# A change to a kernel

A Trainium2 kernel in raw Bass for eight cores. Each change is traced through the code before it is run; then its result is given, and at the end why.

## The inputs

From the reference program:

~~~python
D_MODEL = 2048
BATCH = 2
SEQ = 8192
DEPTH = 1
HEAD_DIM = 128
BLOCK = 128
EPS = 1e-6
DIL_PATTERNS = ((128, 1), (512, 4), (2048, 16))
N_GROUPS = len(DIL_PATTERNS)
A_HEADS_PER_GROUP = 8
A_HEADS = N_GROUPS * A_HEADS_PER_GROUP
A_WIDTH = A_HEADS * HEAD_DIM
A_OUT = A_HEADS_PER_GROUP * HEAD_DIM
B_Q_HEADS = 16
B_KV_HEADS = 2
B_GROUP = B_Q_HEADS // B_KV_HEADS
B_WINDOW = 128
B_Q_WIDTH = B_Q_HEADS * HEAD_DIM
B_KV_WIDTH = B_KV_HEADS * HEAD_DIM
D_FF = 4 * D_MODEL
N_ATTN_HEADS = B_Q_HEADS + A_HEADS
OFF_QA = 0
OFF_KA = OFF_QA + A_WIDTH
OFF_VA = OFF_KA + A_WIDTH
OFF_QB = OFF_VA + A_WIDTH
OFF_KB = OFF_QB + B_Q_WIDTH
OFF_VB = OFF_KB + B_KV_WIDTH
OFF_GA = OFF_VB + B_KV_WIDTH
OFF_GB = OFF_GA + D_MODEL
IN_COLS = OFF_GB + D_MODEL
kernel_name = "hybrid_dilated_swa_sink_gated_block"
def setup_inputs(seed: int = 0) -> dict:
    key = jax.random.key(seed)
    ks = jax.random.split(key, 15)
    f32 = jnp.float32
    def w(k, shape, fan_in):
        return jax.random.normal(k, shape, f32) * (fan_in ** -0.5)
    def gain(k, shape):
        return 1.0 + 0.1 * jax.random.normal(k, shape, f32)
    return {
        "x": jax.random.normal(ks[0], (BATCH, SEQ, D_MODEL), f32),
        "norm1_g": gain(ks[1], (DEPTH, D_MODEL)),
        "w_in": w(ks[2], (DEPTH, D_MODEL, IN_COLS), D_MODEL),
        "q_norm_a": gain(ks[3], (DEPTH, HEAD_DIM)),
        "k_norm_a": gain(ks[4], (DEPTH, HEAD_DIM)),
        "q_norm_b": gain(ks[5], (DEPTH, HEAD_DIM)),
        "k_norm_b": gain(ks[6], (DEPTH, HEAD_DIM)),
        "sinks_b": 0.5 * jax.random.normal(ks[7], (DEPTH, B_Q_HEADS), f32),
        "w_branch_a": w(ks[8], (DEPTH, A_OUT, D_MODEL), A_OUT),
        "w_branch_b": w(ks[9], (DEPTH, B_Q_WIDTH, D_MODEL), B_Q_WIDTH),
        "w_out": w(ks[10], (DEPTH, D_MODEL, D_MODEL), D_MODEL),
        "norm2_g": gain(ks[11], (DEPTH, D_MODEL)),
        "w_ff1": w(ks[12], (DEPTH, D_MODEL, D_FF), D_MODEL),
        "w_ff2": w(ks[13], (DEPTH, D_FF, D_MODEL), D_FF),
    }
~~~

## The kernel

This version passes the check below. Parts that the changes do not touch are left out, as marked.

~~~python
import math
from contextlib import ExitStack
from dataclasses import dataclass
import numpy as np
import ml_dtypes
import concourse.bass as bass
import concourse.mybir as mybir
from concourse.bass_utils import run_bass_kernel_spmd
F32 = mybir.dt.float32
BF16 = mybir.dt.bfloat16
AF = mybir.ActivationFunctionType
ALU = mybir.AluOpType
D = 2048
NCH = 16
TOWN = 2048
# ... lines 16 to 34 left out
GB = Grp("b", 1, 128, 2)
# ... lines 36 to 56 left out
    for kind, i in jobs:
# ... lines 58 to 63 left out
    def at(self, name, shape, dtype, off):
        nbytes = int(np.prod(shape[1:])) * (4 if dtype == F32 else 2)
        assert off % 32 == 0 and self.base + off + nbytes <= self.limit, (name, off, nbytes)
        self.n += 1
        return self.nc.alloc_sbuf_tensor_at(f"{name}_{self.n}", list(shape), dtype, offset=self.base + off)
# ... lines 69 to 75 left out
        self.eng, self.seen = eng, {}
    def wait_ge(self, sem, value):
        if self.seen.get(sem.name, 0) < value:
            self.seen[sem.name] = value
            self.eng.wait_ge(sem, value)
# ... lines 81 to 122 left out
class Plan:
# ... lines 124 to 127 left out
        self.nv = self.nva = self.nvd = self.nf = self.ng = self.nsum = self.main = 0
# ... lines 129 to 143 left out
    def add(self, kind, **kw):
        it = Item(kind, **kw)
        self.order.append(it)
        return it
# ... lines 148 to 173 left out
    def values(self, g, blk, pieces, ncols, col0, bank, t0=0, halo_copy=False):
        self.nv += 1
        s = (self.nv - 1) % self.stages
        it = Item("val", n=self.nv, g=g, i=blk, pieces=pieces, ncols=ncols, col0=col0, bank=bank, t0=t0,
                  halo_copy=halo_copy, bank_free=self.bank_free[bank], stage=s, stage_use=self.stage_uses[s])
# ... lines 179 to 188 left out
    def proj(self, piece, t0, n, dst, halo_copy=False, **kw):
        self.nf += 1
        b = self.main_bank()
        it = Item("proj", n=self.nf, pieces=(piece,), t0=t0, ncols=n, bank=b, bank_free=self.bank_free[b],
                  job=dst, halo_copy=halo_copy, **kw)
# ... lines 194 to 198 left out
    def gate(self, i, piece):
# ... lines 200 to 203 left out
        it = Item("gate", n=self.ng, i=i // 4, j=i % 4, pieces=(piece,), bank=b, bank_free=self.bank_free[b],
                  stage=s, stage_use=self.z_uses[s])
# ... lines 206 to 219 left out
        it.stage, it.stage_use, it.pieces = s, self.o_uses[s], (idx,)
        self.o_uses[s] += 1
        self.o_stored[idx].append((s, 16 * self.o_uses[s]))
    def add_pv(self, st):
        g, h, _, is_b, slot, _ = UNITS[st // 4]
        it = self.add("pv", i=st // 4, j=st % 4, n=st)
# ... lines 226 to 234 left out
    def norm_stage(self):
# ... lines 236 to 238 left out
        vb = 0
# ... lines 240 to 287 left out
    def v_slab(self, g, pieces, ncols, col0):
        for blk in range(g.nblk):
            r, jb = divmod(blk, g.nb)
            t0 = g.start + g.d * 128 * jb + r
# ... lines 292 to 332 left out
    def attention_stage(self):
# ... lines 334 to 356 left out
        for kind, i in plan:
            job(kind, i)
        fin = []
        for st in range(STEPS):
            u, f = divmod(st, 4)
            self.add("scores", i=u, j=f, n=st)
            row, ng = per_step[st]
# ... lines 364 to 367 left out
            if st > 0:
                fin += self.add_pv(st - 1)
            if fin:
                self.add_fin(*fin.pop(0))
            if f == 1 and u >= 1:
                if u + 1 < NU:
                    self.add("prep", i=u + 1)
                g, h, _, is_b, _, bj = UNITS[u - 1]
                if not is_b and h < 7:
                    self.add("kload", g=g, i=h + 1, n=u)
                    self.add("vload", g=g, i=h + 1, n=u)
                elif is_b and bj == 7:
                    self.add("kload", g=GB, i=1, n=u)
# ... lines 381 to 386 stand in the diff
        self.add("oload")
        self.flush()
        self.z_slots = 6
        for i in range(NG - TAIL, NG):
            if i == NG - 8:
                self.add("tload")
# ... lines 393 to 399 left out
B11, B21, B22, T1, T2, T3, T4 = range(7)
PRODUCT = {"P1": (0, "A11", B11, True), "P2": (0, "A12", B21, False), "P6": (1, "S2", T2, True),
           "P7": (1, "A21", T3, False), "P4": (1, "A22", T4, False), "P5": (2, "S1", T1, True),
           "P3": (2, "S4", B22, False)}
BRANCH = {"a11": (6, "Wa0", 0), "a12": (7, "Wa0", 1), "a21": (6, "Wa1", 0), "a22": (7, "Wa1", 1)}
QUARTER = {"11": (0, 0), "12": (0, 1), "21": (1, 0), "22": (1, 1)}
# ... lines 406 to 418 left out
class Tail:
    def __init__(self, plan):
        self.quads = []
        nd = ne = nu = na = ncb = 0
        for p in range(2):
            stages = [("D", 0), ("E", 0)] + [(k, s) for s in range(4) for k in "UY"]
            for kind, s in stages:
                src = 80 * p + 8 if kind == "U" else len(self.quads) - 8
# ... lines 427 to 467 left out
    def products(self, q):
# ... lines 469 to 471 left out
        if q.kind == "D":
            rest = ["P6", "P5", "a11", "a12", "P7", "P2", "a21", "a22", "P3", "P4"]
        else:
            rest = ["P6", "P5", "P2", "P7", "P3"] + (["P4"] if q.i == 159 else [])
        return names + [(q.i, x) for x in rest]
def area_of(n):
    return (n + 6) % 8
SLOPES = alibi_slopes()
UNITS = []
# ... lines 481 to 494 left out
    for st in range(STEPS):
# ... lines 496 to 505 left out
def build_program():
    nc = bass.Bass("TRN2", target_bir_lowering=False, dynamic_dma_scratch_size=4096)
    def dram(name, shape, dt, kind):
        return nc.dram_tensor(name, list(shape), dt, kind=kind).ap()
    xe = dram("xe", [TEXT, D], F32, "ExternalInput")
    w_in = dram("w_in", [NPIECE, 128, 2048], F32, "ExternalInput")
    norm1_g = dram("norm1_g", [1, D], F32, "ExternalInput")
    g2_in = dram("g2t", [128, NCH], F32, "ExternalInput")
    gvec_in = dram("gvec", [128, 4], F32, "ExternalInput")
    sinks_in = dram("sinks", [1, 16], F32, "ExternalInput")
    w_ba = dram("w_ba", [8, 2, 128, 1024], F32, "ExternalInput")
    w_bb = dram("w_bb", [8, 4, 128, 1024], F32, "ExternalInput")
    w_out = dram("w_out", [8, 4, 128, 1024], F32, "ExternalInput")
    w_ff1 = dram("w_ff1", [32, 4, 128, 1024], F32, "ExternalInput")
    w_ff2 = dram("w_ff2", [32, 4, 128, 1024], F32, "ExternalInput")
    xT_in = dram("xT", [NCH, 128, TOWN], F32, "ExternalInput")
    ident_in = dram("ident", [128, 128], BF16, "ExternalInput")
    rtab_in = dram("rtab", [128, 5, 128], F32, "ExternalInput")
    out = dram("out", [NCH, 128, TOWN], F32, "ExternalOutput")
    ks = {g.name: dram("ks_" + g.name, [g.nheads, 128, g.ktot], BF16, "Internal") for g in AGRPS + [GB]}
# ... lines 526 to 532 stand in the diff
    tail = Tail(plan)
    quads = tail.quads
    psum = [nc.alloc_psum_tensor(f"bank{i}", [128, 512], F32) for i in range(8)]
    CB = 4224
    carea = Area(nc, CB, CB + 1216)
    ident = carea.at("ident", [128, 128], BF16, 0)
# ... lines 539 to 544 left out
    st = [carea.at(f"st{i}", [128, 4], F32, 768 + 32 * i) for i in range(3)]
    A = Area(nc, CB + 1216, 229344)
    W0, OWN, HAL = 0, 32768, 98304
    RX = HAL + 65536
# ... lines 549 to 571 left out
    Dacc = A.at("Dacc", [128, TOWN], F32, off + 8192)
# ... lines 573 to 575 left out
    Qt = [A.at(f"Qt{i}", [128, TOWN], BF16, RX + 4096 * i) for i in range(3)]
    ost = [A.at(f"ost{i}", [128, 512], BF16, (RX + 12288 + 1024 * i) if i < 3 else (W0 + 28672 + 1024 * (i - 3)))
# ... lines 578 to 585 left out
    s1 = [A.at(f"s1{i}", [128, 512], F32, W0 + 24576 + 2048 * i) for i in range(2)]
    t16 = A.at("t16", [128, 512], F32, W0 + 28672)
    U = A.at("U", [128, 7, 8, 512], BF16, OWN)
    t15 = A.at("t15", [128, 512], F32, OWN + 57344)
    r2b = A.at("r2b", [128, 1024], F32, OWN + 59392)
    x12 = [A.at(f"x12{i}", [128, 512], BF16, OWN + 63488 + 1024 * i) for i in range(2)]
# ... lines 592 to 609 stand in the diff
    sems(*[f"kin_{g.name}" for g in AGRPS + [GB]], *[f"vin_{g.name}" for g in AGRPS + [GB]])
    sems("ones", "x_sq", "x_ln", "x_rstd", "x_norm", "x_tr", "x_tc0", "x_tc1", "hb", "gvs", "esx")
    sems("v_mm", "v_act", "v_dve", "f_mm", "f_sq", "f_sum", "f_ln", "f_rb", "f_out", "g_mm", "g_act", "g_dve")
    sems("e_c", "e_p", "s_mm", "p_exp", "p_t", "p_s", "pv_mm", "ps_mm", "r_ln", "r_rec", "o_b", "o_a0", "d_copy",
# ... lines 614 to 620 stand in the diff
            e.wait_ge(S[ev[0]], ev[1])
    def weight(p):
        return w[plan.slots.of[p]]
    def weight_in(e, p):
        e.wait_ge(S[f"w_in{plan.slots.of[p]}"], 16 * plan.slots.use[p])
    def hsl(c, t0, n):
        return hH[:, c, t0:t0 + n] if t0 < TOWN else hO[:, c, t0 - TOWN:t0 - TOWN + n]
# ... lines 628 to 631 left out
    def step_free(st, names, bank):
        if st == 0:
            return plan.attn_free[bank]
        kind, n = STEP_N[st - 1]
# ... lines 636 to 661 left out
        for src in (a, b):
# ... lines 663 to 667 left out
        eng.tensor_tensor(out=wblock(q, name)[:], in0=wblock(q, a)[:], in1=wblock(q, b)[:], op=op).then_inc(S["wsum"], 1)
# ... lines 669 to 684 left out
        eng.tensor_tensor(out=H[:, o, :, :], in0=H[:, a, :, :], in1=H[:, b, :, :],
                          op=ALU.subtract).then_inc(S["ocomb"], 1)
# ... lines 687 to 709 left out
    def pe_program(eng):
        e = Q(eng)
        e.wait_ge(S["ones"], 1)
        for it in order:
# ... lines 714 to 811 left out
        def bank_ready(q, r):
# ... lines 813 to 817 left out
            if o.kind == "D":
                e.wait_ge(S[("m_gb", "m_c", "m_c")[r]], (4 * o.kd + 2, 3 * o.kd + 3, 3 * o.kd + 2)[r])
            elif o.kind == "U":
                e.wait_ge(S[("u_relu", "uc", "uc")[r]], 3 * o.ku + (1, 3, 2)[r])
            else:
                e.wait_ge(S[("acc11", "acc21", "acc12")[r]], o.ka + 1)
        def product(q, name):
# ... lines 825 to 828 left out
            else:
                e.wait_ge(S["wsum"], 4 * q.i + {"S1": 1, "S2": 2, "A21": 3, "S4": 4}[wname])
# ... lines 831 to 834 left out
            elif name == "P7":
                e.wait_ge(S["t16"], q.i + 1)
            elif name == "P3":
                e.wait_ge(S["t15"], q.i + 1)
            elif q.kind == "D":
                e.wait_ge(S["m_c"], 3 * q.kd + 1)
            elif q.kind == "U":
                e.wait_ge(S["uc"], 3 * q.ku + 1)
            else:
                e.wait_ge(S["acc22"], q.ka + 1)
            src = U if q.kind in "EY" else H
            for c in range(8):
                operand_in(e, q, op, c)
                mm = eng.matmul(psum[3 * (q.i % 2) + r][:, :], lhsT=wblock(q, wname)[:, 128 * c:128 * c + 128],
                                rhs=src[:, op, c, :], start=first and c == 0, stop=c == 7,
                                skip_group_check=not first)
            mm.then_inc(S["prod"], 1)
# ... lines 852 to 869 stand in the diff
                if name in BRANCH:
                    branch(quads[i], name)
                else:
                    product(quads[i], name)
                if q.kind == "U" and q.s == 0 and q.n == 1 and name == "P5":
                    for t in range(2):
                        e.wait_ge(S["hl_lo"], 2 * q.p + t + 1)
                        e.wait_ge(S["m_ga"], 4 * (8 * q.p + 8))
                        eng.matmul(psum[6 + t][:, :], lhsT=ones[:], rhs=hl[t][0], start=True, stop=False)
                        eng.matmul(psum[6 + t][:, :], lhsT=ones[:], rhs=hl[t][1], start=False,
                                   stop=True).then_inc(S["n2_sum"], 1)
    def act_program(eng):
        e = Q(eng)
        nb_b = 0
        for it in order:
            k, n = it.kind, it.n
            if k == "norm":
# ... lines 887 to 893 left out
                eng.activation(out=xs[s][:], in_=xt[t][:], func=AF.Square,
                               accum_out=st[t][:, 0:1]).then_inc(S["x_sq"], 1)
# ... lines 896 to 899 left out
                eng.activation(out=st[t][:, 2:3], in_=st[t][:, 1:2], func=AF.Exp,
                               scale=-0.5).then_inc(S["x_rstd"], 1)
            elif k == "tr" and it.j == 0:
                j = it.i
                e.wait_ge(S["x_tr"], 2 * j + 1)
                h, t0 = (hH, 128 * j) if j < 16 else (hO, 128 * j - TOWN)
# ... lines 906 to 908 left out
            elif k == "val" and it.stage % 2 == 0:
                e.wait_ge(S["v_mm"], n)
                e.wait_ge(S[f"v_out{it.stage}"], 16 * it.stage_use)
                if it.stage >= 4:
                    after(e, plan.halo_free)
                eng.copy(out=vst[it.stage][:, 0:it.ncols], in_=psum[it.bank][:, 0:it.ncols]).then_inc(S["v_act"], 1)
# ... lines 915 to 939 left out
            elif k == "prep":
                u = it.i
                g, _, a, is_b = UNITS[u][:4]
# ... lines 943 to 953 left out
                else:
                    eng.activation(out=Ep[s][:, 128:512].rearrange("p (a b) -> p a b", a=3),
                                   in_=custom_ap(rtab, 128 * pidx, [[0, 3], [1, 128]]), func=AF.Exp,
                                   scale=a).then_inc(S["e_p"], 1)
            elif k == "scores":
                for role in range(2):
                    e.wait_ge(S["s_mm"], 2 * n + role + 1)
# ... lines 961 to 965 left out
                    eng.activation(out=Pexp[n % 2][:, 512 * role:512 * role + 512], in_=psum[4 + role][:, :],
                                   func=AF.Exp).then_inc(S["p_exp"], 1)
            elif k == "pv":
                u, f = it.i, it.j
                g, h, _, is_b, _, bj = UNITS[u]
                if is_b:
# ... lines 972 to 981 left out
                    eng.activation(out=r[:], in_=r[:], func=AF.Exp, scale=-1.0).then_inc(S["r_rec"], 1)
# ... lines 983 to 987 left out
            elif k == "fin":
# ... lines 989 to 991 left out
                eng.activation(out=d, in_=d, func=AF.Ln).then_inc(S["n_ln"], 1)
                e.wait_ge(S["n_ln"], 4 * h + c + 1)
                eng.activation(out=d, in_=d, func=AF.Exp, scale=-1.0).then_inc(S["n_rec"], 1)
        def snapshot(q):
            if q.i >= 2:
                o = quads[q.i - 2]
                if o.kind == "D":
                    e.wait_ge(S["m_gb"], 4 * o.kd + 4)
                elif o.kind == "U":
                    e.wait_ge(S["u_act"], 3 * o.ku + 3)
                else:
                    e.wait_ge(S["t16"], o.i + 1)
                    e.wait_ge(S["t15"], o.i + 1)
                    e.wait_ge(S["acc_t"], 3 * o.ka + 3)
# ... lines 1006 to 1009 left out
        def sigmoids(kd):
            p, n = divmod(kd, 8)
            e.wait_ge(S[f"gt_in{kd % 2}"], 32 * (kd // 2 + 1))
            for j in range(2):
                g = gt[p][kd % 2][:, j, :, :]
# ... lines 1015 to 1021 stand in the diff
            if x == "12":
                dst = x12[q.kc % 2][:]
                e.wait_ge(S["comb"], 4 * (q.kc - 2) + 2)
            else:
                dst = H[:, {"11": B11, "22": B22, "21": B21}[x], q.n, :]
# ... lines 1027 to 1032 stand in the diff
                else:
                    e.wait_ge(S["g_mm"], NG)
                sq_ = r2b[:, 512 * t:512 * t + 512]
            else:
                m = nsqacc(q, y)
                sq_ = rt[m % 2][:]
                if m - 2 > 30 * q.p:
# ... lines 1040 to 1046 stand in the diff
                    e.wait_ge(S["ps_mm"], STEPS)
            eng.activation(out=sq_, in_=a, func=AF.Square).then_inc(S["sqe"], 1)
        def up(q, x):
            y = ("11", "22", "21").index(x)
            operand_free(e, q)
            if x == "11":
                prod_done(e, q.i, "P2")
                src, dst = psum[3 * (q.i % 2)][:, :], rt[0][:]
                e.wait_ge(S["sqacc"], 30 * (q.p + 1))
                e.wait_ge(S["u_act"], 3 * q.ku)
            else:
                src = dst = t15[:] if x == "22" else s1[q.i % 2][:]
                e.wait_ge(S["uc"], 3 * q.ku + y + 1)
            if q.s == 0 and q.n in (4, 5):
                e.wait_ge(S["n2_sum"], 2 * q.p + 2)
            eng.activation(out=dst, in_=src, func=AF.Relu).then_inc(S["u_relu"], 1)
            e.wait_ge(S["u_relu"], 3 * q.ku + y + 1)
            eng.activation(out=U[:, (B11, B22, B21)[y], q.n, :], in_=dst, func=AF.Square).then_inc(S["u_act"], 1)
        def norm_factors(p):
            for t in range(2):
                r = r2b[:, 512 * t:512 * t + 512]
                e.wait_ge(S["n2_sum"], 2 * p + t + 1)
# ... lines 1069 to 1079 stand in the diff
            if q.kind == "D" and q.n < 7:
                sigmoids(q.kd + 1)
            elif q.kind == "Y" and q.s == 3 and q.n == 7 and q.p == 0:
                sigmoids(8)
# ... lines 1084 to 1094 stand in the diff
                up(q, "11")
                up(q, "22")
    def gate_stage_free(e, job):
        e.wait_ge(S[f"z_out{job.stage}"], 16 * job.stage_use)
        if job.stage_use == 0 and job.stage < 2:
            for s in (2 * job.stage, 2 * job.stage + 1):
# ... lines 1101 to 1104 left out
    def dve_program(eng):
# ... lines 1106 to 1108 left out
        for it in order:
            k, n = it.kind, it.n
            if k == "norm":
                j = it.i
                e.wait_ge(S["x_rstd"], j + 1)
                e.wait_ge(S["c_g1"], 16)
                eng.scalar_tensor_tensor(out=xs[j % 2][:], in0=xt[j % 3][:], scalar=st[j % 3][:, 2:3], in1=g1b[:],
                                         op0=ALU.mult, op1=ALU.mult).then_inc(S["x_norm"], 1)
            elif k == "tr" and it.j == 1:
                j = it.i
                e.wait_ge(S["x_tr"], 2 * j + 2)
                h, t0 = (hH, 128 * j) if j < 16 else (hO, 128 * j - TOWN)
# ... lines 1121 to 1123 left out
            elif k == "val" and it.stage % 2 == 1:
                e.wait_ge(S["v_mm"], n)
                e.wait_ge(S[f"v_out{it.stage}"], 16 * it.stage_use)
# ... lines 1127 to 1130 left out
            elif k == "hcopy":
# ... lines 1132 to 1134 left out
                eng.tensor_copy(out=hB[:], in_=hH[:, :, TOWN - 128:TOWN]).then_inc(S["hb"], 1)
            elif k == "gvs":
                e.wait_ge(S["c_gvec"], 16)
                eng.tensor_scalar(out=gvs[:], in0=gvec[:], scalar1=math.sqrt(128.0), scalar2=None,
                                  op0=ALU.mult).then_inc(S["gvs"], 1)
            elif k == "ep":
                job = it.job
                nn, r = job.ncols, rb[(n - 1) % 3][:, 0:job.ncols]
                src = psum[job.bank][:, 0:nn]
                e.wait_ge(S["f_rb"], n)
                if job.job[0] == "k":
                    _, g, s, t = job.job
# ... lines 1147 to 1149 left out
                    dst, gcol = perm(kst[s], g.d, g.L, t, nn), gvec[:, 3:4] if g is GB else gvec[:, 1:2]
                else:
                    _, g, u, t = job.job
# ... lines 1153 to 1158 left out
                    dst, gcol = perm(Qt[u % 3], g.d, g.Lq, t, nn), gvs[:, 2:3] if g is GB else gvs[:, 0:1]
                if g.d > 1:
                    src = src.rearrange("p (u r) -> p u r", r=g.d)
# ... lines 1162 to 1169 left out
            elif k == "scores":
# ... lines 1171 to 1179 left out
                for role, em in ((0, e_prev), (1, e_cur)):
                    o = PT[p][:, 512 * role:512 * role + 512]
                    i0 = Pexp[p][:, 512 * role:512 * role + 512]
                    if len(em.ap) > 2:
                        o = o.rearrange("p (a b) -> p a b", a=4)
                        i0 = i0.rearrange("p (a b) -> p a b", a=4)
# ... lines 1186 to 1199 left out
            elif k == "pv":
                u, f = it.i, it.j
                g, h, _, is_b, _, _ = UNITS[u]
                cs = slice(512 * f, 512 * f + 512)
                if is_b:
# ... lines 1205 to 1208 left out
                    eng.tensor_tensor(out=ost[it.stage][:], in0=psum[6][:, :], in1=rec[n % 2][:],
                                      op=ALU.mult).then_inc(S["o_b"], 1)
# ... lines 1211 to 1235 left out
            elif k == "fin":
# ... lines 1237 to 1241 left out
                eng.tensor_tensor(out=ost[it.stage][:], in0=Oacc[:, cs], in1=Dacc[:, cs],
                                  op=ALU.mult).then_inc(S["o_fin"], 1)
# ... lines 1244 to 1246 left out
            elif k == "tsum":
                for x in range(4):
                    weight_sum(e, eng, quads[0], x)
        def bank(q, r):
            return psum[3 * (q.i % 2) + r][:, :]
        def kept_sums(q, x):
            e.wait_ge(S["snap"], q.i + 1)
            prod_done(e, q.i, "P6" if x == "t16" else "P5")
            if q.i == 0:
                if x == "t16":
                    for z in range(NOST):
# ... lines 1258 to 1265 stand in the diff
            buf = H if q.kind == "E" else U
            n = 4 * q.kc + x
            f = x12[q.kc % 2][:]
            if x == 0:
                if q.kind == "E":
                    e.wait_ge(S["h2"], 4 * q.ke + 3)
                elif q.kind == "U":
                    e.wait_ge(S["u12"], q.ku + 1)
                    e.wait_ge(S["u_act"], 3 * q.ku + 1)
                else:
                    e.wait_ge(S["m_add"], 4 * q.kd + 3)
                operand_free(e, q)
                o, a, b = T1, f, buf[:, B11, q.n, :]
            elif x == 1:
                if q.kind == "U":
                    e.wait_ge(S["u_act"], 3 * q.ku + 2)
                o, a, b = T3, buf[:, B22, q.n, :], f
            elif x == 2:
                e.wait_ge(S["comb"], 4 * q.kc + 1)
                o, a, b = T2, buf[:, B22, q.n, :], buf[:, T1, q.n, :]
            else:
                if q.kind == "E":
# ... lines 1288 to 1295 stand in the diff
                o, a, b = T4, buf[:, B21, q.n, :], buf[:, T2, q.n, :]
            eng.tensor_tensor(out=buf[:, o, q.n, :], in0=a, in1=b, op=ALU.subtract).then_inc(S["comb"], 1)
        def next_sum(q, x):
            if q.i + 1 < nquad:
                weight_sum(e, eng, quads[q.i + 1], x)
        def merge_quad(q):
            p, kd = q.p, q.kd
            g = gt[p][kd % 2]
            def gate(j, x):
                o, t = QUARTER[x]
                return g[:, j, o, 512 * t:512 * t + 512]
            def branch_a(x):
                b, _, _ = BRANCH["a" + x]
                prod_done(e, q.i, "a" + x)
                e.wait_ge(S["sig"], 2 * kd + 2)
                eng.tensor_tensor(out=gate(0, x), in0=psum[b][:, :], in1=gate(0, x), op=ALU.mult).then_inc(S["m_ga"], 1)
            def gate_b(x, src):
                e.wait_ge(S["sig"], 2 * kd + 2)
                eng.tensor_tensor(out=gate(1, x), in0=src, in1=gate(1, x), op=ALU.mult).then_inc(S["m_gb"], 1)
            def merged(x, dst):
                eng.tensor_tensor(out=dst, in0=gate(0, x), in1=gate(1, x), op=ALU.add).then_inc(S["m_add"], 1)
# ... lines 1317 to 1323 left out
            e.wait_ge(S["t15"], q.i + 1)
            eng.tensor_tensor(out=t15[:], in0=bank(q, 1), in1=t15[:], op=ALU.add).then_inc(S["m_c"], 1)
            e.wait_ge(S["m_c"], 3 * kd + 1)
# ... lines 1327 to 1331 left out
            e.wait_ge(S["m_ga"], 4 * kd + 1)
            e.wait_ge(S["m_gb"], 4 * kd + 2)
# ... lines 1334 to 1337 left out
            e.wait_ge(S["m_ga"], 4 * kd + 4)
            merged("22", U[:, B22, q.n, :])
            prod_done(e, q.i, "P3")
            e.wait_ge(S["t16"], q.i + 1)
            eng.tensor_tensor(out=t16[:], in0=bank(q, 2), in1=t16[:], op=ALU.add).then_inc(S["m_c"], 1)
            e.wait_ge(S["m_c"], 3 * kd + 2)
            gate_b("12", t16[:])
            e.wait_ge(S["m_gb"], 4 * kd + 3)
            merged("12", x12[q.kc % 2][:])
            combine(q, 0)
            combine(q, 1)
            combine(q, 2)
            prod_done(e, q.i, "P4")
            eng.tensor_tensor(out=s1[q.i % 2][:], in0=bank(q, 1), in1=s1[q.i % 2][:], op=ALU.add).then_inc(S["m_c"], 1)
            e.wait_ge(S["m_c"], 3 * kd + 3)
            gate_b("21", s1[q.i % 2][:])
            e.wait_ge(S["m_gb"], 4 * kd + 4)
            merged("21", U[:, B21, q.n, :])
            combine(q, 3)
        def acc_of(q, x):
            o, t = QUARTER[x]
            return acc[area_of(q.n)][:, o, 512 * t:512 * t + 512]
        def acc_ready(q):
# ... lines 1361 to 1367 stand in the diff
            acc_ready(q)
            for x, t, done in (("22", t15, "t15"), ("12", t16, "t16"), ("21", s1[q.i % 2], "t16")):
                e.wait_ge(S[done], q.i + 1)
                if q.kind == "Y" and q.s:
                    e.wait_ge(S["acc" + x], q.ka - 7)
                a = acc_of(q, x)
                eng.tensor_tensor(out=a, in0=a, in1=t[:], op=ALU.add).then_inc(S["acc_t"], 1)
        def acc_sum(q, x):
            name, r, kept = {"11": ("P2", 0, 0), "22": ("P7", 1, 1), "12": ("P3", 2, 2), "21": ("P4", 1, 3)}[x]
            prod_done(e, q.i, name)
            e.wait_ge(S["acc_t"], 3 * q.ka + kept)
            a = acc_of(q, x)
            eng.tensor_tensor(out=a, in0=bank(q, r), in1=a, op=ALU.add).then_inc(S["acc" + x], 1)
# ... lines 1381 to 1384 left out
        def split_squares(p):
            for t in range(2):
                sq_ = r2b[:, 512 * t:512 * t + 512]
                hi, lo = hl[t]
                e.wait_ge(S["sqacc"], 30 * p + 30)
                prod_done(e, quads[80 * p + 15].i, "P4")
                eng.tensor_copy(out=hi, in_=sq_).then_inc(S["hl_hi"], 1)
                e.wait_ge(S["hl_hi"], 2 * p + t + 1)
                eng.tensor_tensor(out=lo, in0=sq_, in1=hi, op=ALU.subtract).then_inc(S["hl_lo"], 1)
        for q in quads:
            if q.kind == "D":
                if q.i:
                    acc_sum(quads[q.i - 1], "21") if quads[q.i - 1].kind == "Y" else None
                merge_quad(q)
                continue
            prev = quads[q.i - 1]
            if prev.kind in "EY":
# ... lines 1402 to 1411 stand in the diff
                next_sum(q, x)
            if q.kind == "U":
                prod_done(e, q.i, "P7")
                e.wait_ge(S["t15"], q.i + 1)
                eng.tensor_tensor(out=t15[:], in0=bank(q, 1), in1=t15[:], op=ALU.add).then_inc(S["uc"], 1)
                next_sum(q, 3)
                prod_done(e, q.i, "P3")
                e.wait_ge(S["t16"], q.i + 1)
                eng.tensor_tensor(out=t16[:], in0=bank(q, 2), in1=t16[:], op=ALU.add).then_inc(S["uc"], 1)
# ... lines 1421 to 1428 stand in the diff
                acc_sum(q, "11")
# ... lines 1430 to 1439 stand in the diff
        e.wait_ge(S[f"o_out{it.stage}"], 16 * it.stage_use)
        if it.stage_use == 0 and it.stage >= 3:
            after(e, plan.slot7_done)
    def sp_program(eng):
        e = Q(eng)
        nb_b = nfin = 0
# ... lines 1446 to 1449 left out
        eng.dma_start(out=ident[:], in_=ident_in[:, :]).then_inc(S["c_id"], 16)
        for it in order:
            k, n = it.kind, it.n
            if k == "consts":
                xload(0)
                eng.dma_start(out=g1b[:], in_=norm1_g.partition_broadcast(128)).then_inc(S["c_g1"], 16)
                xload(1)
                xload(2)
            elif k == "consts2":
                eng.dma_start(out=gvec[:], in_=gvec_in[:, :]).then_inc(S["c_gvec"], 16)
                eng.dma_start(out=esink[:], in_=sinks_in.partition_broadcast(128)).then_inc(S["c_sink"], 16)
                eng.dma_start(out=g2[:], in_=g2_in[:, :]).then_inc(S["c_g2"], 16)
                eng.dma_start(out=rtab[:], in_=rtab_in[:, :, :]).then_inc(S["c_rtab"], 16)
            elif k == "norm" and it.i + 3 < 32:
                xload(it.i + 3)
            elif k == "val":
                h0, nh, s = it.col0 // 128, it.ncols // 128, it.stage
                if it.g is GA2:
                    dst = vn["a2"][h0:h0 + nh, 128 * it.i:128 * it.i + 128, :].rearrange("h p c -> p h c")
                else:
                    dst = vn[it.g.name][h0:h0 + nh, :, it.i, :].rearrange("h p c -> p h c")
# ... lines 1471 to 1473 left out
            elif k == "kstore":
                e.wait_ge(S["f_out"], n)
                eng.dma_start(out=ks[it.g.name][it.i], in_=kst[it.stage][:, 0:it.g.ktot]
                              ).then_inc(S[f"k_out{it.stage}"], 16)
            elif k == "kload":
                s, v = plan.k_stored[it.g.name, it.i]
                e.wait_ge(S[f"k_out{s}"], v)
                if n:
                    e.wait_ge(S["s_mm"], 8 * n)
# ... lines 1483 to 1485 left out
            elif k == "vload":
# ... lines 1487 to 1493 left out
                if it.g is GA2:
                    for jb in range(2):
                        src = vn["a2"][it.i, TOWN * jb:TOWN * jb + TOWN, :].rearrange("(p r) c -> p r c", r=16)
                        eng.dma_start(out=Vt["a2"][:, 16 * jb:16 * jb + 16, :], in_=src).then_inc(sem, 16)
                else:
                    eng.dma_start(out=Vt[it.g.name][:, :, :], in_=vn[it.g.name][it.i]).then_inc(sem, 16)
            elif k == "pv" and UNITS[it.i][3]:
                nb_b += 1
                e.wait_ge(S["o_b"], nb_b)
                out_store(eng, it)
            elif k == "fin":
                nfin += 1
# ... lines 1506 to 1520 stand in the diff
                eng.dma_start(out=gt[p][kd % 2][:, j, :, :],
                              in_=gz[16 * j + n:16 * j + n + 9:8, :, 1024 * p:1024 * p + 1024].rearrange(
                                  "h p t -> p h t")).then_inc(S[f"gt_in{kd % 2}"], 16)
        def residual_in(p, n):
            eng.dma_start(out=acc[area_of(n)][:, :, :],
                          in_=xT_in[n:n + 9:8, :, 1024 * p:1024 * p + 1024].rearrange("h p t -> p h t")
                          ).then_inc(S[f"xr_in{area_of(n)}"], 16)
        def store(p, n, o, t, count):
            eng.dma_start(out=out[n + 8 * o, :, 1024 * p + 512 * t:1024 * p + 512 * (t + count)],
                          in_=acc[area_of(n)][:, o, 512 * t:512 * (t + count)]).then_inc(S[f"y_out{area_of(n)}"], 16)
        e.wait_ge(S["s_mm"], 2 * STEPS)
# ... lines 1532 to 1541 left out
        for p in range(2):
# ... lines 1543 to 1566 left out
            if p:
                for n in (6, 7):
                    e.wait_ge(S[f"y_out{area_of(n)}"], 48)
                    residual_in(p, n)
            else:
                prod_done(e, quads[71].i, "P4")
                heads_in(1)
            for n in range(8):
                r = 32 * p + 4 * n
                if n:
                    e.wait_ge(S["rmul"], r)
                    store(p, n - 1, 1, 0, 1)
                e.wait_ge(S["rmul"], r + 2)
# ... lines 1580 to 1603 stand in the diff
        def wload(p, s, freed):
            after(e, freed)
            eng.dma_start(out=w[s][:], in_=w_in[p]).then_inc(S[f"w_in{s}"], 16)
# ... lines 1607 to 1616 stand in the diff
            if q.n == 0 and y < 2:
                return
            m = nsqacc(q, y)
            t = QUARTER[x][1]
            dst = r2b[:, 512 * t:512 * t + 512]
            e.wait_ge(S["sqe"], 4 * q.ke + y + 1)
# ... lines 1623 to 1647 stand in the diff
            elif it.kind == "gate2":
                job = it.job
                e.wait_ge(S["g_dve" if job.stage % 2 else "g_act"], job.evict_n)
                eng.dma_start(out=gz[job.i, :, 512 * job.j:512 * job.j + 512], in_=zst[job.stage][:]
                              ).then_inc(S[f"z_out{job.stage}"], 16)
        for name in tail.blocks(quads[1]):
            block_load(quads[1], name)
        nv = 0
        for q in quads:
            prev = quads[q.i - 1]
            if q.i and prev.kind == "E":
                add_squares(prev, "21")
            elif q.i and prev.kind == "Y" and prev.s == 3:
# ... lines 1661 to 1674 stand in the diff
            elif q.kind == "Y" and q.s == 3:
                for x in ("11", "22", "12"):
                    scale_down(q, x)
        scale_down(quads[-1], "21")
    with nc.Block() as block:
        @block.sync
        def _(e):
            sp_program(e)
        @block.gpsimd
        def _(e):
            pool_program(e)
        @block.scalar
        def _(e):
            act_program(e)
        @block.vector
        def _(e):
            dve_program(e)
        @block.tensor
        def _(e):
# ... lines 1694 to 1711 left out
    for kind, i in c_order()[0]:
# ... lines 1713 to 1716 left out
    for i, (kind, c0, c) in enumerate(piece_columns()):
# ... lines 1718 to 1779 left out
~~~

## The check

Each version is built for the chip and then run in the instruction-level simulator with its race detector on. The run must end, and the outputs must be finite and agree with the reference within bounds. A version can fail by a data race, a semaphore race, a deadlock, NaN or inf, wrong values, a read of memory that it has not written, or a refusal by the build. The simulator fills memory that was never written with NaN and refuses most reads of bytes that still belong to an earlier tile. The race detector takes semaphore waits and drains, with what follows from them, as order. Queue order serves between TensorE's matmuls and transposes, except in the row-tile case below; on another engine it does not order a compute instruction's write after an earlier compute instruction's read, whatever the distance. It also counts as data races, when nothing orders them, two engines on one PSUM bank and 32-partition quadrant, reads included; two matmuls from different row tiles of one tiling mode into one bank and quadrant; and two Pool instructions in which different Q7 cores both read or both write the same 16 partitions, the cores being counted from each operand's start partition. A wait on an engine's compute instruction covers its earlier compute instructions. Most reads of SBUF or PSUM bytes last written under another tensor's name are refused, padding included.

## Change 1, to the kernel above

~~~diff
--- before.py
+++ after.py
@@ -381,6 +381,8 @@
                     self.add("vload", g=GB, i=1, n=u)
             for kind, i in ng:
                 job(kind, i)
+            if st % 4 == 3:
+                self.add("cache", i=st // 4, n=st)
         self.add_pv(STEPS - 1)
         for h, c in fin:
             self.add_fin(h, c)
@@ -526,7 +528,9 @@
     vn = {g.name: dram("vn_" + g.name, [g.nheads, 128, g.nblk, 128], BF16, "Internal") for g in (GA0, GA1, GB)}
     vn["a2"] = dram("vn_a2", [8, TEXT, 128], BF16, "Internal")
     gz = dram("gz", [32, 128, TOWN], F32, "Internal")
-    oTd = dram("oTd", [24, 128, TOWN], BF16, "Internal")
+    oTd = dram("oTd", [4, 3, 128, 8, 512], BF16, "Internal")
+    wdc = dram("wdc", [8, 6, 128, 1024], BF16, "Internal")
+    wec = dram("wec", [8, 4, 128, 1024], BF16, "Internal")
     plan = Plan()
     plan.build()
     order = plan.order
@@ -592,18 +596,17 @@
     H = A.at("H", [128, 7, 8, 512], BF16, HAL)
     ACC = HAL + 57344
     acc = [A.at(f"acc{i}", [128, 2, 1024], F32, ACC + 8192 * i) for i in range(8)]
-    oA = [A.at(f"oA{p}", [128, 8, 1024], BF16, ACC + (0, 49152)[p]) for p in range(2)]
+    oA = [A.at(f"oA{p}", [128, 2, 8, 512], BF16, ACC + (0, 49152)[p]) for p in range(2)]
     gt = [[A.at(f"gt{p}{i}", [128, 2, 2, 1024], F32, ACC + (16384, 0)[p] + 16384 * i) for i in range(2)]
           for p in range(2)]
     rt = [A.at(f"rt{i}", [128, 512], F32, (ACC + 65536, W0 + 30720)[i]) for i in range(2)]
     hl = [(U[:, t, 4, :], U[:, t, 5, :]) for t in range(2)]
-    vb = [rt[1][:], A.at("v1", [128, 512], F32, OWN + 55296)[:]]
     S = {}
     es = ExitStack()
     def sems(*names):
         for name in names:
             S[name] = es.enter_context(nc.semaphore(name))
-    sems("c_id", "c_g1", "c_gvec", "c_sink", "c_g2", "c_rtab")
+    sems("c_id", "c_g1", "c_gvec", "c_sink", "c_g2", "c_rtab", "wcache")
     for pre, n in (("x_in", 3), ("w_in", TSLOT), ("v_out", 8), ("k_out", 2), ("z_out", 6), ("o_out", NOST), ("o_in", 5),
                    ("gt_in", 2), ("xr_in", 8), ("y_out", 8)):
         sems(*[f"{pre}{i}" for i in range(n)])
@@ -614,7 +617,7 @@
          "o_add", "d_add", "n_ln", "n_rec", "o_fin")
     sems("prod", "wsum", "snap", "t16", "t15", "comb", "ocomb")
     sems("sig", "m_ga", "m_c", "m_gb", "m_add")
-    sems("acc_t", "acc11", "acc22", "acc12", "acc21", "h2", "sqe", "sqacc", "hl_hi", "hl_lo", "n2_sum", "n2_ln", "n2_exp")
+    sems("acc_t", "acc11", "acc22", "acc12", "acc21", "h2", "sqe", "sqacc", "hl_hi", "hl_lo", "n2_sum", "n2_ln", "n2_exp", "r2")
     sems("uc", "u_relu", "u_act", "u12", "vmul", "rmul")
     def after(e, ev):
         if ev:
@@ -852,18 +855,18 @@
         def branch(q, name):
             b, wname, t = BRANCH[name]
             block_in(e, q, wname)
-            e.wait_ge(S["o_in0"], 16 * (q.p + 1))
+            e.wait_ge(S["o_in0"], 32 * (q.p + 1))
             if name in ("a21", "a22"):
                 e.wait_ge(S["m_ga"], 4 * q.kd + (1 if name == "a21" else 2))
             elif q.n:
                 e.wait_ge(S["m_ga"], 4 * q.kd - (1 if name == "a11" else 0))
             elif q.p:
-                e.wait_ge(S["n2_ln"], 2)
+                e.wait_ge(S["n2_ln"], 4)
             else:
                 after(e, step_free(STEPS, OUT_FREE if b == 6 else SUM_FREE, b))
             for c in range(8):
                 mm = eng.matmul(psum[b][:, :], lhsT=wblock(q, wname)[:, 128 * c:128 * c + 128],
-                                rhs=oA[q.p][:, c, 512 * t:512 * t + 512], start=c == 0, stop=c == 7)
+                                rhs=oA[q.p][:, t, c, :], start=c == 0, stop=c == 7)
             mm.then_inc(S["prod"], 1)
         for q in quads:
             for i, name in tail.products(q):
@@ -1015,7 +1018,6 @@
                 eng.activation(out=g, in_=g, func=AF.Sigmoid).then_inc(S["sig"], 1)
         def second_norm(q, x):
             o, t = QUARTER[x]
-            y = ("11", "22", "12", "21").index(x)
             a = acc[area_of(q.n)][:, o, 512 * t:512 * t + 512]
             e.wait_ge(S["acc" + x], q.ka + 1)
             e.wait_ge(S["c_g2"], 16)
@@ -1027,6 +1029,11 @@
                 operand_free(e, q)
             eng.activation(out=dst, in_=a, func=AF.Copy,
                            scale=g2[:, q.n + 8 * o:q.n + 8 * o + 1]).then_inc(S["h2"], 1)
+        def squared(q, x):
+            o, t = QUARTER[x]
+            y = ("11", "22", "12", "21").index(x)
+            a = acc[area_of(q.n)][:, o, 512 * t:512 * t + 512]
+            e.wait_ge(S["acc" + x], q.ka + 1)
             if q.n == 0 and y < 2:
                 if q.p:
                     e.wait_ge(S["rmul"], 32)
@@ -1040,7 +1047,6 @@
                     e.wait_ge(S["sqacc"], m - 2)
                 elif q.p:
                     e.wait_ge(S["u_act"], 96)
-                    e.wait_ge(S["vmul"], 32)
                 else:
                     for z in range(NOST):
                         e.wait_ge(S[f"o_out{z}"], 16 * plan.o_uses[z])
@@ -1069,11 +1075,14 @@
                 eng.activation(out=r, in_=psum[6 + t][:, :], func=AF.Ln, scale=1.0 / D, bias=EPS).then_inc(S["n2_ln"], 1)
             for t in range(2):
                 r = r2b[:, 512 * t:512 * t + 512]
-                e.wait_ge(S["n2_ln"], 2 * p + t + 1)
-                eng.activation(out=vb[t], in_=r, func=AF.Exp).then_inc(S["n2_exp"], 1)
-            for t in range(2):
-                r = r2b[:, 512 * t:512 * t + 512]
-                eng.activation(out=r, in_=r, func=AF.Exp, scale=-1.0).then_inc(S["n2_exp"], 1)
+                e.wait_ge(S["n2_ln"], 4 * p + t + 1)
+                eng.activation(out=r, in_=r, func=AF.Exp).then_inc(S["n2_exp"], 1)
+        def inverse_factors(p):
+            e.wait_ge(S["vmul"], 32 * p + 32)
+            e.wait_ge(S["n2_exp"], 2 * p + 2)
+            eng.activation(out=r2b[:], in_=r2b[:], func=AF.Ln).then_inc(S["n2_ln"], 2)
+            e.wait_ge(S["n2_ln"], 4 * p + 4)
+            eng.activation(out=r2b[:], in_=r2b[:], func=AF.Exp, scale=-1.0).then_inc(S["r2"], 1)
         sigmoids(0)
         for q in quads:
             snapshot(q)
@@ -1084,11 +1093,16 @@
             prev = quads[q.i - 1]
             if q.i and prev.kind == "E":
                 second_norm(prev, "21")
+                squared(prev, "21")
             elif q.i and prev.kind == "U":
                 up(prev, "21")
             if q.kind == "E":
                 for x in ("11", "22", "12"):
                     second_norm(q, x)
+                for x in ("11", "22", "12"):
+                    squared(q, x)
+            elif q.kind == "Y" and q.s == 1 and q.n == 4:
+                inverse_factors(q.p)
             elif q.kind == "U":
                 if q.s == 0 and q.n == 1:
                     norm_factors(q.p)
@@ -1258,8 +1272,16 @@
                         e.wait_ge(S[f"o_out{z}"], 16 * plan.o_uses[z])
                 else:
                     e.wait_ge(S["g_mm"], NG)
-            if x == "t15" and q.i and quads[q.i - 1].kind == "U":
-                e.wait_ge(S["u_act"], 3 * quads[q.i - 1].ku + 2)
+            o = quads[q.i - 1]
+            if q.i and o.kind == "U":
+                if x == "t16":
+                    e.wait_ge(S["u12"], o.ku + 1)
+                else:
+                    e.wait_ge(S["u_act"], 3 * o.ku + 2)
+            elif q.i and o.kind == "D":
+                e.wait_ge(S["m_gb"], 4 * o.kd + (3 if x == "t16" else 1))
+            elif q.i:
+                e.wait_ge(S["acc_t"], 3 * o.ka + (2 if x == "t16" else 1))
             eng.tensor_tensor(out=(t16 if x == "t16" else t15)[:], in0=bank(q, 1 if x == "t16" else 2),
                               in1=s1[q.i % 2][:], op=ALU.add).then_inc(S[x], 1)
         def combine(q, x):
@@ -1288,8 +1310,6 @@
                     e.wait_ge(S["h2"], 4 * q.ke + 4)
                 elif q.kind == "U":
                     e.wait_ge(S["u_act"], 3 * q.ku + 3)
-                    if q.s == 0 and q.n >= 6:
-                        e.wait_ge(S["vmul"], 32 * q.p + 16)
                 else:
                     e.wait_ge(S["m_add"], 4 * q.kd + 4)
                 e.wait_ge(S["comb"], 4 * q.kc + 3)
@@ -1361,7 +1381,7 @@
             if q.kind == "E":
                 e.wait_ge(S[f"xr_in{area_of(q.n)}"], 16 * (q.p + 1))
             elif q.s == 0:
-                e.wait_ge(S["vmul"], 32 * q.p + 32)
+                e.wait_ge(S["vmul"], 32 * q.p + 4 * q.n + 4)
             else:
                 e.wait_ge(S["acc21"], q.ka - 7)
         def acc_kept(q):
@@ -1402,10 +1422,16 @@
                 acc_sum(prev, "21")
             elif prev.kind == "U":
                 up21(prev)
-            kept_sums(q, "t16")
-            if prev.kind in "EU":
+            if prev.kind in "EU" and prev.n == 7:
+                kept_sums(q, "t16")
                 combine(prev, 3)
-            kept_sums(q, "t15")
+                kept_sums(q, "t15")
+            else:
+                kept_sums(q, "t16")
+                kept_sums(q, "t15")
+                if prev.kind in "EU":
+                    for x in range(4):
+                        combine(prev, x)
             if q.kind in "EY":
                 acc_kept(q)
             for x in range(3):
@@ -1421,8 +1447,9 @@
                 e.wait_ge(S["uc"], 3 * q.ku + 2)
                 eng.scalar_tensor_tensor(out=x12[q.kc % 2][:], in0=t16[:], scalar=0.0, in1=t16[:], op0=ALU.max,
                                          op1=ALU.mult).then_inc(S["u12"], 1)
-                for x in range(3):
-                    combine(q, x)
+                if q.n == 7:
+                    for x in range(3):
+                        combine(q, x)
                 if q.s == 0 and q.n == 0:
                     split_squares(q.p)
             else:
@@ -1430,10 +1457,10 @@
                 acc_sum(q, "22")
                 next_sum(q, 3)
                 acc_sum(q, "12")
-                if q.kind == "E":
+                if q.kind == "E" and q.n == 7:
                     for x in range(3):
                         combine(q, x)
-                elif q.s == 3 and q.p == 0 and 3 <= q.n < 7:
+                elif q.kind == "Y" and q.s == 3 and q.p == 0 and 3 <= q.n < 7:
                     head_comb(e, eng, 1, q.n - 3)
         acc_sum(quads[-1], "21")
     def out_stage_free(e, it):
@@ -1506,15 +1533,12 @@
                 e.wait_ge(S["o_fin"], nfin)
                 out_store(eng, it)
         def heads_in(p):
-            t0 = 1024 * p
-            for op, i0, t in ((B11, 8, 0), (B21, 16, 0), (B22, 16, 1), (T3, 8, 1)):
+            for op, g, t in ((B11, 1, 0), (T3, 1, 1), (B22, 2, 1), (B21, 2, 0)):
                 k = 4 if op == T3 else 1 + op
-                eng.dma_start(out=H[:, op, :, :],
-                              in_=oTd[i0:i0 + 8, :, t0 + 512 * t:t0 + 512 * t + 512].rearrange("i p t -> p i t")
-                              ).then_inc(S[f"o_in{k}"], 16)
+                eng.dma_start(out=H[:, op, :, :], in_=oTd[2 * p + t, g]).then_inc(S[f"o_in{k}"], 16)
         def branch_heads_in(p):
-            eng.dma_start(out=oA[p][:, :, :], in_=oTd[0:8, :, 1024 * p:1024 * p + 1024].rearrange("i p t -> p i t")
-                          ).then_inc(S["o_in0"], 16)
+            for t in range(2):
+                eng.dma_start(out=oA[p][:, t, :, :], in_=oTd[2 * p + t, 0]).then_inc(S["o_in0"], 16)
         def gates_in(kd):
             p, n = divmod(kd, 8)
             for j in range(2):
@@ -1580,24 +1604,20 @@
                 store(p, n, 1, 1, 1)
                 e.wait_ge(S["rmul"], r + 3)
                 store(p, n, 0, 0, 2)
-                if p == 0 and n == 4:
+                if p == 0 and n == 3:
                     for k in (6, 7):
                         e.wait_ge(S[f"y_out{k}"], 48)
                     branch_heads_in(1)
-                if p == 0 and n == 6:
-                    for k in (0, 1):
+                if p == 0 and n in (4, 6):
+                    for k in (n - 4, n - 3):
                         e.wait_ge(S[f"y_out{k}"], 48)
-                    gates_in(8)
+                    gates_in(8 + (n == 6))
             e.wait_ge(S["rmul"], 32 * p + 32)
             store(p, 7, 1, 0, 1)
-            if p == 0:
-                for k in (2, 3):
-                    e.wait_ge(S[f"y_out{k}"], 48)
-                gates_in(9)
         for k in range(8):
             e.wait_ge(S[f"y_out{k}"], 96)
     def out_store(eng, it):
-        eng.dma_start(out=oTd[it.pieces[0], :, 512 * it.j:512 * it.j + 512], in_=ost[it.stage][:]
+        eng.dma_start(out=oTd[it.j, it.pieces[0] // 8, :, it.pieces[0] % 8, :], in_=ost[it.stage][:]
                       ).then_inc(S[f"o_out{it.stage}"], 16)
     def pool_program(eng):
         e = Q(eng)
@@ -1607,10 +1627,12 @@
         def block_load(q, name):
             slot_ready(e, q, name)
             if q.kind == "D" and name[0] == "W":
-                src = w_ba[q.n, int(name[2])]
+                src = wdc[q.n, 4 + int(name[2])]
             else:
                 x = ("A21", "A22", "A11", "A12").index(name)
-                src = {"D": w_bb, "E": w_out, "U": w_ff1, "Y": w_ff2}[q.kind][8 * q.s + q.n, x]
+                src = {"D": wdc, "E": wec, "U": w_ff1, "Y": w_ff2}[q.kind][8 * q.s + q.n, x]
+            if q.kind in "DE":
+                e.wait_ge(S["wcache"], 16 * 40)
             eng.dma_start(out=wblock(q, name)[:], in_=src).then_inc(S[f"w_in{tail.slot[q.i, name]}"], 16)
         def add_squares(q, x):
             y = ("11", "22", "12", "21").index(x)
@@ -1623,25 +1645,34 @@
             e.wait_ge(S["sqacc"], m - 1)
             eng.tensor_tensor(out=dst, in0=dst, in1=rt[m % 2][:], op=ALU.add).then_inc(S["sqacc"], 1)
         def scale_up(p, m):
-            t, rest = divmod(m, 16)
-            n, o = divmod(rest, 2)
-            t = 1 - t
+            n, x = divmod(m, 4)
+            o, t = divmod(x, 2)
             a = acc[area_of(n)][:, o, 512 * t:512 * t + 512]
-            e.wait_ge(S["n2_exp"], 4 * p + 2)
+            e.wait_ge(S["n2_exp"], 2 * p + 2)
             e.wait_ge(S["h2"], 32 * p + 32)
             e.wait_ge(S["sqe"], 32 * p + 32)
-            eng.tensor_tensor(out=a, in0=a, in1=vb[t], op=ALU.mult).then_inc(S["vmul"], 1)
+            eng.tensor_tensor(out=a, in0=a, in1=r2b[:, 512 * t:512 * t + 512], op=ALU.mult).then_inc(S["vmul"], 1)
         def scale_down(q, x):
             o, t = QUARTER[x]
             a = acc[area_of(q.n)][:, o, 512 * t:512 * t + 512]
             e.wait_ge(S["acc" + x], q.ka + 1)
-            e.wait_ge(S["n2_exp"], 4 * q.p + 4)
+            e.wait_ge(S["r2"], q.p + 1)
             eng.tensor_tensor(out=a, in0=a, in1=r2b[:, 512 * t:512 * t + 512], op=ALU.mult).then_inc(S["rmul"], 1)
         for it in order:
             if it.kind == "wload":
                 if it.i == 4:
                     e.wait_ge(S["x_in2"], 16)
                 wload(it.i, it.stage, it.mm)
+            elif it.kind == "cache":
+                e.wait_ge(S["s_mm"], 2 * it.n + 2)
+                if it.i < 16:
+                    dst, src = wdc[it.i // 2, 2 * (it.i % 2):2 * (it.i % 2) + 2], w_bb[it.i // 2, 2 * (it.i % 2):2 * (it.i % 2) + 2]
+                elif it.i < 24:
+                    dst, src = wdc[it.i - 16, 4:6], w_ba[it.i - 16]
+                else:
+                    n, x = divmod(it.i - 24, 2)
+                    dst, src = wec[n, 2 * x:2 * x + 2], w_out[n, 2 * x:2 * x + 2]
+                eng.dma_start(out=dst, in_=src).then_inc(S["wcache"], 16)
             elif it.kind == "tload":
                 for name in tail.blocks(quads[0]):
                     block_load(quads[0], name)
@@ -1661,14 +1692,10 @@
                 scale_down(prev, "21")
             for name in tail.blocks(quads[q.i + 2]) if q.i + 2 < nquad else []:
                 block_load(quads[q.i + 2], name)
-                if q.kind == "U" and q.s == 0 and q.n >= 2 and nv < 32 * q.p + 32:
+                ups = 0 if q.s else {"U": 3 if q.n >= 2 else 0, "Y": 2 if q.n < 7 else 0}.get(q.kind, 0)
+                if name in ("A21", "A22", "A11")[:ups]:
                     scale_up(q.p, nv - 32 * q.p)
                     nv += 1
-            if q.kind == "U" and q.s == 0 and q.n >= 2:
-                for _ in range(2):
-                    if nv < 32 * q.p + 32:
-                        scale_up(q.p, nv - 32 * q.p)
-                        nv += 1
             if q.kind == "E":
                 for x in ("11", "22", "12"):
                     add_squares(q, x)
~~~

### Trace

1. Hunks in order.
 - Plan: `self.add("cache", i=st // 4, n=st)` at each fourth step.
 - DRAM: `oTd` becomes [4,3,128,8,512]; `wdc` [8,6,128,1024] and `wec` [8,4,128,1024] are new, BF16.
 - SBUF: `oA` reshaped at equal size; `vb` and its tensor `v1` removed. Semaphores `wcache` and `r2` added.
 - PE: `branch` waits `o_in0` 32(p+1) and `n2_ln` 4, and reads `oA[q.p][:, t, c, :]`.
 - ACT: `squared` split from `second_norm`; `norm_factors` works in place in `r2b`; `inverse_factors` added at Y, s=1, n=4.
 - DVE: waits in `kept_sums`; `combine` moved into the next quad unless n=7; `acc_ready` waits 32p+4n+4.
 - SP: head loads from the new layout; gate and head prefetches moved earlier.
 - Pool: `block_load` from the caches; `scale_up` renumbered and spread; cache copies added.

2. Cache count. There are 24 A heads and, with `bj == 7` closing the first of 2 KV heads, 16 B units, so 40 units and 160 steps. Every row read by `block_load` (x 0..3, or 4+Wa index) is written. Forty times 16 equals the awaited `16 * 40`, which only full completion of all copies reaches. The copies cast F32 to BF16 from Pool; the Trainium skill's DMA page puts casting DMAs on GpSimd, so the engine is legal.

3. Can the new Pool wait `s_mm` 2n+2 hang? At st=3 it wants 8, the two increments of four steps. The cache item follows its own step's `scores` and jobs in `order`. PE needs for those scores only items placed earlier, so Pool items behind the cache are not among them as far as the printed order shows. The planner's deferral of `gate2` and `wload` is partly left out. `tload`, the first reader, comes after the loop, so all 40 copies are issued before Pool waits 640. No cycle appears.

4. `oTd`. A store goes to `oTd[j, idx//8, :, idx%8, :]`, shape [128,512], matching `ost`. Old (i0=8, t=0, p=1) covered columns 1024..1535, which is j=2, group 1; new `oTd[2 * p + t, g]` gives [2,1]. The other three map likewise: T3 group 1 t=1, B22 group 2 t=1, B21 group 2 t=0. The semaphore k stays tied to op, so the changed issue order is harmless. `oA` gets two DMAs on `o_in0`, 32 per p, and PE waits for the full 32 and 64.

5. Scale factors. `norm_factors` writes Ln to `r2b[t]`, waits 4p+t+1, and Exp leaves v in place. `scale_up` multiplies by v, waiting `n2_exp` 2p+2. `inverse_factors` waits `vmul` 32p+32, so all Pool reads of v are finished, then raises `n2_ln` by 2 to 4p+4 and `r2` to p+1 after 1/v. `scale_down` waits `r2`. The skill's overview states compute semaphores step by 1; an increment of 2 on an ACT instruction is therefore a place to doubt. The printed code gives no builder check on it, and the count itself is consistent: 2, 4, then 6, 8.
   At p=1 `squared` overwrites `r2b` after `rmul` 32, by which time every `scale_down` of p=0 has read it. PE's `n2_ln` 4 lies after both bank reads by Ln.

6. Removed `vb` waits. `v1` overlapped U's T4 at n=6,7, and `rt[1]` was `vb[0]`. Neither holds v now. Does ACT's first p=1 write of `rt[1]` still follow Pool's last read? ACT already waited `sqacc` 30 in `up(..., "11")` of p=0, so it does. `rt[0]` keeps `u_act` 96.

7. Number of `scale_up`s. U s=0 n=2..7 gives 6·3=18; Y s=0 n=0..6 gives 7·2=14; total 32. With m=4n+2o+t, Y quad n needs m below 4n+4. By the end of the previous Pool loop: n=0 needs 4, has 18; n=5 needs 24, has 28; n=6 needs 28, has 30; n=7 needs 32, has 32.
   Is there a cycle at n=7? The last one is issued in Pool's Y6 loop after loading A22 for the quad Y6+2. Even if that slot were freed only by P4 of Y6, PE runs it off `acc22` of Y6 and earlier banks; DVE's wait for 32 comes in `acc_kept(Y7)`, later than those. `slot_ready` is left out, but this pessimistic case still moves.

8. `acc` ordering: each `scale_up` waits `h2` and `sqe` 32p+32, hence all ACT reads; DVE then waits for its four tiles, so the shorter threshold suffices.

9. Delayed `combine`. `kept_sums` used to lean on combine's waits. It now waits for the last readers of t16/t15: after U, `u12` and `u_act` 3ku+2; after D, `m_gb` +3 and +1 (gate 12 uses t16; gate 22 from t15 comes first, since bank 0 is tied to +2); after E/Y, `acc_t` +2 and +1, matching the order 22, 12, 21.
   x12: quad kc is combined in quad kc+1; ACT's write for kc+2 waits `comb` 4kc+2, and DVE's `u12` write follows `combine(…,3)`, which waited `comb` 4kc+3. The write after read is thus ordered by a semaphore, not queue order.

10. Could delay starve PE? For n<7 the next quad reads the other buffer. For n=7, P6 and P5 of the next stage need T2 and T1, which combines 0..2 still make in their own quad; combine 3 sits between t16 and t15 and waits for ACT's "21" step, fed by DVE's earlier `acc_sum` or `up21`. `comb` numbers stay in order because quad 6's four come before quad 7's three.

11. `squared`: `sqe` still rises 11, 22, 12, 21. The "12" square waits `sqacc` from (q,"11"), a Pool add that waits for earlier `sqe`; `h2` of "22" and "12" no longer waits behind the "11" and "22" squares.

12. SP. Area of n is (n+6)%8. `oA[1]` covers areas 6,7 (n=0,1), whose third stores are issued by loop 2, before n==3. `gt[1][0]` covers areas 0,1 (n=2,3), done at loop 4; `gt[1][1]` covers 2,3 (n=4,5), done at loop 6. All `y_out` 48 waits are reachable, and gates 8 and 9 are each loaded once.

13. No fault was found. The riskiest new access is the in-place reuse of `r2b`, closed by `e.wait_ge(S["vmul"], 32 * p + 32)` with `r2` before `scale_down`. Residual doubt lies in the increment of 2, the DRAM-to-DRAM casting copy with a small scratch, and unseen planner lines. The forecast is a pass.

Verdict before the run: it passes the check (chance of passing: 82 in 100).

### Result

The version passed the check. It also gave the right result on a Trainium2 chip.

## Why change 1 passed

A near version failed with a data race:

~~~text
RaceCondition: Single-core race (core 0)
WRITE(t16_88_140) without proper synchronization with prior op READ(t16_88_140) which is DVE instruction #1629, but this WRITE is only synchronized with DVE instructions through #1628.
Prior Instruction I-13994 : DVE TensorScalarPtr out=[dt.bfloat16@x121_93_145_set:[[512, 128], [1, 512]]] in=[dt.float32@t16_88_140_set:[[512, 128], [1, 512]], 0, dt.float32@t16_88_140_set:[[512, 128], [1, 512]]] op0=AluOpType.max reverse0=False op1=AluOpType.mult reverse1=False apply_transpose=False is_tensor_scalar_addr=False is_scalar_tensor_tensor=True is_tensor_tensor_scan=False negate_second_output=False  update:S[u12]++1
[cut]
~~~

From that version to this one:

~~~diff
--- before.py
+++ after.py
@@ -1273,6 +1273,14 @@
                 else:
                     e.wait_ge(S["g_mm"], NG)
-            if x == "t15" and q.i and quads[q.i - 1].kind == "U":
-                e.wait_ge(S["u_act"], 3 * quads[q.i - 1].ku + 2)
+            o = quads[q.i - 1]
+            if q.i and o.kind == "U":
+                if x == "t16":
+                    e.wait_ge(S["u12"], o.ku + 1)
+                else:
+                    e.wait_ge(S["u_act"], 3 * o.ku + 2)
+            elif q.i and o.kind == "D":
+                e.wait_ge(S["m_gb"], 4 * o.kd + (3 if x == "t16" else 1))
+            elif q.i:
+                e.wait_ge(S["acc_t"], 3 * o.ka + (2 if x == "t16" else 1))
             eng.tensor_tensor(out=(t16 if x == "t16" else t15)[:], in0=bank(q, 1 if x == "t16" else 2),
                               in1=s1[q.i % 2][:], op=ALU.add).then_inc(S[x], 1)
~~~

The likeliest place to break was the write of `t16` in `kept_sums`. In the earlier kernel every U quad ran `combine(q, 0)` in its own loop, and its `e.wait_ge(S["u12"], q.ku + 1)` made the DVE wait for the `scalar_tensor_tensor` that reads `t16` before the next quad's `kept_sums(q, "t16")` rewrote it. The change moves the combines of U quads other than `n == 7` behind both kept sums, so that wait would come too late.

`kept_sums` now carries it itself: after a U quad, `t16` waits for `e.wait_ge(S["u12"], o.ku + 1)`. The near version lacks exactly these lines and kept only the old `t15` wait. Its message names the prior read, DVE #1629, which updates `S[u12]`, and a write to `t16` synchronized only through #1628, one instruction short. The writer's instruction is not printed; it is likely the next U quad's kept sum.

The deciding rule comes from the check's text and the message: queue order on DVE does not order a write after an earlier read. The D and E/Y branches repeat waits already met, in `merge_quad` (`m_gb` 4kd+3) and `acc_sum` (`acc_t`). The passing version is right on the chip; the near version on a chip: not run.

The trace in hindsight. The forecast was right. Step 9 decided it: it paired each rewrite of `t16` and `t15` with its last reader. Its words "kept_sums used to lean on combine's waits" are too wide: only `t16` after a U quad did. `t15` after U had its own `u_act` wait, and no combine waits for `m_gb` or `acc_t`. The other recounted figures hold: 40·16=640, 18+14=32, `n2_ln` 2, 4, 6, 8. The last step named `r2b` as the riskiest access instead. Step 2's 40 units, step 7's slot argument and step 9's order of the D gates rest partly on left-out lines. The result settles the increment of 2 and the casting copies, on simulator and chip.

To carry over. When a consumer that waits on a semaphore is moved behind a later write on the same engine, check which earlier reads its wait ordered and whether the write now waits for them itself.
